# A change to a kernel

A Trainium2 kernel in Tile. Each change is traced through the code before it is run; then its result is given, and at the end why.

## The inputs

From the reference program:

~~~python
D_MODEL = 1024
BATCH = 1
SEQ = 256
DEPTH = 2
CHUNK = 64
Q_BLOCK = 128
SSD_HEADS = 16
SSD_HEAD_DIM = 64
SSD_INNER = SSD_HEADS * SSD_HEAD_DIM
SSD_GROUPS = 2
SSD_STATE = 128
SSD_CONV = 4
SSD_CONV_DIM = SSD_INNER + 2 * SSD_GROUPS * SSD_STATE
SB_HEADS = 8
SB_HEAD_DIM = 64
SB_WIDTH = SB_HEADS * SB_HEAD_DIM
MLA_HEADS = 8
MLA_Q_RANK = 256
MLA_KV_RANK = 128
MLA_NOPE = 64
MLA_ROPE = 32
MLA_V = 64
ROPE_THETA = 10000.0
FOX_HEADS = 8
FOX_HEAD_DIM = 64
FOX_WIDTH = FOX_HEADS * FOX_HEAD_DIM
EVEN_IN = SSD_INNER + SSD_CONV_DIM + SSD_HEADS + 3 * SB_WIDTH
EVEN_OUT = SSD_INNER + SB_WIDTH
ODD_IN = MLA_Q_RANK + MLA_KV_RANK + MLA_ROPE + 3 * FOX_WIDTH + FOX_HEADS
ODD_OUT = MLA_HEADS * MLA_V + FOX_WIDTH
MOE_GROUPS = 4
MOE_EXPERTS_PER_GROUP = 4
MOE_EXPERTS = MOE_GROUPS * MOE_EXPERTS_PER_GROUP
MOE_TOP_K = 2
MOE_FF = 256
DEEPNORM_ALPHA = (2.0 * DEPTH) ** 0.25
DEEPNORM_BETA = (8.0 * DEPTH) ** -0.25
LN_EPS = 1e-5
RMS_EPS = 1e-6
N_EVEN = (DEPTH + 1) // 2
def setup_inputs(seed=0):
    out = dict(first_inputs(seed))
    for name, value in second_inputs(seed + 1).items():
        if name != "x":
            out[name + "_2"] = value
    return out
def setup_inputs(seed=0):
    import zlib
    import numpy as np
    out = dict(_drawn_inputs(seed))
    spreads = {}
    factors = {'ev_d_skip': 6.202,
     'ev_norm_g': 2.96,
     'od_q_norm_g': 8.0,
     'od_kv_norm_g': 8.0,
     'moe_b_group': 8.0,
     'moe_b_expert': 4.306,
     'l1_da_q_norm_2': 3.183,
     'l1_da_k_norm_2': 3.714,
     'l1_da_lambda_q1_2': 2.964,
     'l1_da_lambda_q2_2': 3.185,
     'l1_da_subln_2': 3.279,
     'l1_moe_norm_2': 3.969}
    for name, (base, spread) in spreads.items():
        noise = np.random.default_rng([zlib.crc32(name.encode()), seed]).standard_normal(out[name].shape)
        drawn = base * np.exp(spread * noise) if base else spread * noise
        out[name] = __import__('jax').numpy.asarray(drawn.astype(out[name].dtype))
    for name, factor in factors.items():
        out[name] = (out[name] * factor).astype(out[name].dtype)
    return out
~~~

## The kernel

This version passes the check below. Parts that the changes do not touch are left out, as marked.

~~~python
import math
from contextlib import ExitStack, contextmanager, nullcontext
import numpy as np
import concourse.bass as bass
import concourse.tile as tile
from concourse import mybir
from concourse.bass import ds
from concourse._compat import with_exitstack
F32 = mybir.dt.float32
F32R = mybir.dt.float32r
BF = mybir.dt.bfloat16
I32 = mybir.dt.int32
AF = mybir.ActivationFunctionType
OP = mybir.AluOpType
AX = mybir.AxisListType
P = 128
D = 1024
S = 256
ALPHA = 4.0 ** 0.25
NEG = -1e30
CAP1 = 64
CAP2 = 128
SMALL = 5
SEQ = (0, 5, 1, 2, 6, 3, 4, 7)
LAMBDA_INIT = 0.8 - 0.6 * math.exp(-0.3)
WBUFS = dict(raw=5, wx=7)
PBUFS = dict(acc=3, tp=2, ms=2, av=1)
SPLIT = 2
AHEAD = 100
FA, FB = 0, 4
W1, WG, W2 = 20, 0, 16
FC, FD = 4, 7
DTC = 3
W0, FH = 8, 2
WP, WQ = 0, 2
H1, H2 = 0, 1
MID = 0
HB = 2
W3 = 8
XL = 1
PRE = "t4/t2/t1/t0"
ORDER = "ACDF"
BUFS = {
    "even": dict(t8=3, t4=7, t2=6, t1=2, t0=2, tz=16),
    "odd": dict(t8=4, t4=5, t2=5, t1=2, t0=6, tz=16),
    "moe1": dict(t8=3, t4=3, t2=5, t1=3, t0=4, tz=16, hz=4, beside=1),
    "sg": dict(t8=6, t4=2, t2=4, t1=1, t0=3, tz=8),
    "ffn": dict(t8=7, t4=0, t2=4, t1=1, t0=1, tz=16),
    "diff": dict(t8=0, t4=7, t2=8, t1=4, t0=8, tz=24, hd=8, acc=3, av=1),
    "moe2": dict(t8=1, t4=0, t2=5, t1=3, t0=4, tz=16, hh=7, hl=7, more=2, beside=1),
}
def two_pi_pieces():
    rest, pieces = 2.0 * math.pi, []
    for _ in range(3):
        e = math.floor(math.log2(rest))
        q = 2.0 ** (e - 7)
        piece = math.floor(rest / q) * q
        pieces.append(piece)
        rest -= piece
    pieces.append(float(np.float32(rest)))
    return pieces
class Fused:
    def __init__(self, ctx, tc, A):
        self.tc, self.nc, self.A = tc, tc.nc, A
        self.cp = ctx.enter_context(tc.tile_pool(name="consts", bufs=1))
        self.xp = ctx.enter_context(tc.tile_pool(name="xs", bufs=2))
        self.pp = ctx.enter_context(tc.tile_pool(name="psum", bufs=1, space=bass.MemoryType.PSUM))
        self.wp = ctx.enter_context(tc.tile_pool(name="weights", bufs=1))
        self.hp = ctx.enter_context(tc.tile_pool(name="inputs", bufs=1))
# ... lines 70 to 76 left out
    def phase(self, name):
        self.bufs = {**WBUFS, **PBUFS, **BUFS[name]}
        with self.tc.tile_pool(name=self.name(name), bufs=1, reuse_waits="tile") as self.ap:
            for tag in PRE.split("/") if PRE and name == "moe1" else ():
                self.T([P, {"t0": 128, "t1": 256, "t2": 512, "t4": 1024, "tz": 32}[tag]], tag=tag)
            yield
    def X(self):
        return self.xp.tile([P, 2, D], F32, name=self.name("x"), tag="x")
    def name(self, s="t"):
        self.n += 1
        return f"{s}_{self.n}"
    def T(self, shape, dtype=F32, tag=None, name=None):
        size = int(np.prod(shape[1:])) * (2 if dtype == BF else 4)
        if tag is None:
            tag = next(t for t, b in (("tz", 128), ("t0", 512), ("t1", 1024), ("t2", 2048), ("t4", 4096), ("t8", 8192)) if size <= b)
        return self.ap.tile(shape, dtype, name=self.name(tag), tag=tag, bufs=self.bufs[tag])
    def HL(self, shape, dtype=F32R):
        return self.hp.tile(shape, dtype, name=self.name("hl"), tag="hl", bufs=2)
    def PS(self, shape, tag, dtype=F32):
        return self.pp.tile(shape, dtype, name=self.name(tag), tag=tag, bufs=PBUFS[tag])
    def C(self, shape, dtype=F32):
        n = self.name("c")
        return self.cp.tile(shape, dtype, name=n, tag=n)
    def selector(self, h):
        return self.picks[:, h:h + 1].to_broadcast([96, P])
    def rows(self, src, n, width):
        nc = self.nc
        out, rest = self.T([96, width], BF), self.T([n, width])
        nc.vector.memset(out, 0.0)
        nc.vector.tensor_copy(out[0:n], src)
        self.tt(rest, src, out[0:n], OP.subtract)
        nc.vector.tensor_copy(out[32:32 + n], rest)
        self.tt(rest, rest, out[32:32 + n], OP.subtract)
        nc.vector.tensor_copy(out[64:64 + n], rest)
        return out
    def act(self, out, in_, func=AF.Copy, **kw):
        return self.nc.scalar.activation(out, in_, func, **kw)
    def tt(self, out, a, b, op):
        return self.nc.vector.tensor_tensor(out, a, b, op=op)
    def ts(self, out, a, s1, s2, op0, op1=None):
        if op1 is None:
            self.nc.vector.tensor_scalar(out, a, s1, s2, op0=op0)
        else:
            self.nc.vector.tensor_scalar(out, a, s1, s2, op0=op0, op1=op1)
    def stt(self, out, a, s, b, op0, op1, **kw):
        return self.nc.vector.scalar_tensor_tensor(out, a, s, b, op0=op0, op1=op1, **kw)
    def mm(self, out, lhsT, rhs, start, stop, **kw):
        return self.nc.tensor.matmul(out, lhsT, rhs, start=start, stop=stop, **kw)
    def mm3(self, out, h, l, wh, wl, start, stop):
        self.mm(out, h, wh, start, False)
        self.mm(out, h, wl, False, False)
        self.mm(out, l, wh, False, stop)
    def awake(self, ps, n):
        for _ in range(n):
            self.mm(ps, self.ident_bf, self.ident_bf[:, None, :].to_broadcast([P, 4, P]), True, True)
    def small_dma(self, out, in_):
        self.nc.gpsimd.dma_start(out, in_)
    def constants(self):
        nc, A = self.nc, self.A
        tmp = ExitStack()
        tp = tmp.enter_context(self.tc.tile_pool(name="setup", bufs=1))
        jp = tp.tile([P, P], I32, name="jp")
# ... lines 139 to 169 left out
        slots = tp.tile([P, P], F32, name="slots")
        ji = tp.tile([P, P], I32, name="ji")
# ... lines 172 to 175 left out
        self.before = {}
        for n in (4, 8):
            ij = tp.tile([P, n, n], I32, name=f"ij{n}")
# ... lines 179 to 186 left out
        nc, A = self.nc, self.A
        def row(ap, n):
            t = self.C([P, n])
            nc.sync.dma_start(t, ap.partition_broadcast(P))
            return t
# ... lines 192 to 202 left out
        rows, at = self.T([64, P]), 0
# ... lines 204 to 211 left out
        def turn():
            ps = self.PS([P, 64], "tp")
            self.nc.tensor.transpose(ps, rows, self.ident[0:64, 0:64])
            self.nc.vector.tensor_copy(cols, ps)
        return turn
    def gcol(self, n, k):
        i, c = self.col[n]
        return self.cols[i][:, c + k:c + k + 1]
    def halved(self, m, n):
        wx = self.wp.tile([P, 2, m, n], F32R, name=self.name("wx"), tag="wx", bufs=WBUFS["wx"])
        return wx[:, 0], wx[:, 1]
    def whole(self, *shape):
        more = self.bufs.get("more", 0)
        n, self.wholes = sum(WBUFS.values()) + more, self.wholes + 1
        if self.wholes % n < WBUFS["raw"]:
            tag = "raw"
        else:
            tag = "more" if self.wholes % n < WBUFS["raw"] + more else "wx"
        return self.piece("whole", [P, *shape], tag)
    def piece(self, name, shape, tag):
        if tag == "more":
            return self.ap.tile(shape, F32, name=self.name(name), tag=tag, bufs=self.bufs[tag])
        return self.wp.tile(shape, F32, name=self.name(name), tag=tag, bufs=WBUFS[tag])
    def slab(self, src, k, n):
        nc = self.nc
        self.raws += 1
        at = self.raws % (WBUFS["raw"] + self.bufs.get("more", 0))
        raw = self.piece("raw", [P, k, n], "raw" if at < WBUFS["raw"] else "more")
        nc.sync.dma_start(raw, src)
        m = k // SPLIT if k % SPLIT == 0 else k
        hs, ls = [], []
        for a in range(0, k, m):
            h, l = self.halved(m, n)
            hold = self.holds.pop(0) if self.holds else None
            with self.tc.issue_after(hold.ins) if hold else nullcontext():
                nc.scalar.copy(h, raw[:, a:a + m])
            fence = self.fences.pop(0) if self.fences else None
            with self.tc.issue_after(fence.ins) if fence else nullcontext():
                self.tt(l, raw[:, a:a + m], h.bitcast(F32), OP.subtract)
            hs += [h[:, i] for i in range(m)]
            ls += [l[:, i] for i in range(m)]
        return hs, ls
    def lone(self, src, k, n):
        raw = self.T([P, k, n], tag="t4")
        self.nc.sync.dma_start(raw, src)
        h, l = (self.T([P, k, n], F32R, tag="t4") for _ in range(2))
        self.split(h, l, raw)
        return [h[:, i] for i in range(k)], [l[:, i] for i in range(k)]
    def kslab(self, w, k0, nk, c0, n):
        return self.slab(w[k0 * P:(k0 + nk) * P, c0:c0 + n].rearrange("(k p) c -> p k c", p=P), nk, n)
    def split(self, h, l, src, scale=None):
        if scale is None:
            self.upper_part = self.nc.scalar.copy(h, src)
            return self.tt(l, src, h.bitcast(F32), OP.subtract)
        else:
            self.upper_part = self.act(h, src, AF.Copy, scale=scale)
            return self.stt(l, src, scale, h.bitcast(F32), OP.mult, OP.subtract)
    def transpose_split(self, x, nkb, gain=None, tag=None, early=False):
        if early:
            h, l = (self.HL([P, nkb, S]) for _ in range(2))
        else:
            h, l = (self.T([P, nkb, S], F32R, tag=tag) for _ in range(2))
        for t in range(2):
            with self.tc.high_priority(AHEAD) if t == 0 and early else nullcontext():
                self.transpose_tokens(x, t, h, l, nkb, gain)
        return h, l
    def transpose_tokens(self, x, t, h, l, nkb, gain):
        s = slice(t * P, (t + 1) * P)
        for k in range(0, nkb, 4):
            n = min(4, nkb - k)
            ps = self.PS([P, 4, P], "tp")
            for a in range(n):
                self.moved = self.nc.tensor.transpose(ps[:, a], x[:, t, (k + a) * P:(k + a + 1) * P], self.ident)
            if gain is None:
                self.turned = self.split(h[:, k:k + n, s], l[:, k:k + n, s], ps[:, 0:n])
            else:
                for a in range(n):
                    self.turned = self.split(h[:, k + a, s], l[:, k + a, s], ps[:, a], self.gcol(gain, 0 if gain == "subln" else k + a))
    def blocks(self, h, l):
        return [(h[:, k], l[:, k]) for k in range(h.shape[1])]
    def gemm_x(self, xs, w, c0, n, evac, tag="acc", late=0):
        pieces = [(hl[a:a + 4], k0 + a) for hl, k0 in xs for a in range(0, len(hl), 4)]
        ps = [self.PS([P, n], tag) for _ in range(2)]
        def part(t, i, wh, wl):
            hl = pieces[i][0]
            s = slice(t * P, (t + 1) * P)
            for k, (h, l) in enumerate(hl):
                self.mm3(ps[t], h[:, s], l[:, s], wh[k], wl[k], i == 0 and k == 0, i == len(pieces) - 1 and k == len(hl) - 1)
        held = []
        for i, (hl, k0) in enumerate(pieces):
            held.append((i, *self.kslab(w, k0, len(hl), c0, n)))
            if i < len(pieces) - late:
                for t in range(2):
                    part(t, *held[-1])
                held.pop()
        for t in range(2):
            for piece in held:
                part(t, *piece)
            evac(t, ps[t])
    def gemm_w(self, h, l, nkb, w, c0, n, evac, tag="acc"):
        wh, wl = self.kslab(w, 0, nkb, c0, n)
        ps = self.PS([P, n // P, S], tag)
        for b in range(n // P):
            for k in range(nkb):
                s = slice(b * P, (b + 1) * P)
                self.mm(ps[:, b], wh[k][:, s], h[:, k], k == 0, False)
                self.mm(ps[:, b], wl[k][:, s], h[:, k], False, False)
                self.mm(ps[:, b], wh[k][:, s], l[:, k], False, k == nkb - 1)
        evac(ps)
    def rstd(self, var, eps, scale, n=2):
        v = self.T([P, n])
        self.ts(v, var, scale, eps, OP.mult, OP.add)
        r = self.T([P, n])
        self.nc.gpsimd.tensor_tensor(r, v, self.rsq[:, 0:n], op=OP.pow)
        return r
    def rstd_log(self, var, eps, scale, shape):
        v, r, u, o = (self.T(shape) for _ in range(4))
        self.ts(v, var, scale, eps, OP.mult, OP.add)
        self.act(r, v, AF.Ln)
        self.act(r, r, AF.Exp, scale=-0.5)
        self.stt(u, r, -0.5, v, OP.mult, OP.mult)
        self.tt(u, u, r, OP.mult)
        self.stt(o, u, 1.5, r, OP.add, OP.mult)
        return o
    def rms_scale(self, x, width, eps, scratch=None):
        ss = self.T([P, 2])
        for t in range(2):
            junk = self.T([P, width]) if scratch is None else scratch[:, t]
            self.act(junk, x[:, t], AF.Square, accum_out=ss[:, t:t + 1])
        return self.rstd(ss, eps, 1.0 / width)
    def norm_rows(self, n, layer):
        rows = self.T([P, 2, D])
        for i, a in enumerate("gb"):
            self.small_dma(rows[:, i], self.A[f"{n}_{a}"][layer].partition_broadcast(P))
        return rows
    def layer_norm(self, r, rows):
        nc = self.nc
        grow, brow = rows[:, 0], rows[:, 1]
        for t in range(2):
            st, mv = self.T([P, 2, 6]), self.T([P, 2])
            for c in range(2):
                nc.vector.bn_stats(st[:, c], r[:, t, c * 512:(c + 1) * 512])
            nc.vector.bn_aggr(mv, st)
            rs = self.rstd(mv[:, 1:2], 1e-5, 1.0, 1)
            half = [slice(c * 512, (c + 1) * 512) for c in range(2)]
            for c in half:
                self.stt(r[:, t, c], r[:, t, c], mv[:, 0:1], grow[:, c], OP.subtract, OP.mult)
            for c in half:
                last = self.stt(r[:, t, c], r[:, t, c], rs, brow[:, c], OP.mult, OP.add)
        self.fences = [None] * 2 + [last] * 4
        return r
    def exp_and_log(self):
        self.tc.keep_in_program_order(self.nc.scalar.preload_act_table_set("natural_log_exp_and_others"))
    def softplus(self, x, n, out):
        a, e, w, l = (self.T([P, n]) for _ in range(4))
        self.ts(a, x, -1.0, None, OP.mult)
        self.tt(a, a, x, OP.max)
        self.act(e, a, AF.Exp, scale=-1.0)
        self.act(l, e, AF.Ln, bias=1.0)
        self.ts(w, e, 1.0, None, OP.add)
        d, q = self.T([P, n]), self.T([P, n])
        self.ts(d, w, 1.0, None, OP.subtract)
        self.ts(q, d, 1e-30, None, OP.max)
        self.nc.vector.reciprocal(q, q)
        self.tt(q, q, e, OP.mult)
        self.tt(l, l, q, OP.mult)
        self.stt(d, d, 0.0, e, OP.is_equal, OP.mult)
        self.tt(l, l, d, OP.add)
        self.stt(out, x, 0.0, l, OP.max, OP.add)
    def even_mixer(self, x):
        nc, A = self.nc, self.A
        w = A["ev_w_in"][0]
        turn = self.columns(nc.scalar, (("conv_w", A["ev_conv_w"][0].rearrange("j c -> (j c)")), ("conv_b", A["ev_conv_b"][0])))
        h, l = self.transpose_split(x, 8, early=True)
        self.fences, self.holds = [self.turned] * FH, [self.upper_part] * FH
        with self.tc.issue_after(self.moved.ins):
            self.awake(self.PS([P, 512], "av"), W0)
        xsT = self.T([P, 8, S])
        bcT = self.T([P, 4, S])
        out = [xsT[:, b] if b < 8 else bcT[:, b - 8] for b in range(12)]
        def convolve(c):
            def conv(ps):
                if c == 0:
                    turn()
                for a in range(2):
                    b, t = 2 * c + a, out[2 * c + a]
                    self.upper_part = self.act(t, ps[:, a], AF.Identity, scale=self.gcol("conv_w", 36 + b), bias=self.gcol("conv_b", b))
                    for j in range(3):
                        o = 3 - j
                        self.turned = self.stt(t[:, o:], ps[:, a, 0:S - o], self.gcol("conv_w", 12 * j + b), t[:, o:], OP.mult, OP.add)
            self.gemm_w(h, l, 8, w, 1024 + 256 * c, 256, conv)
        for c in range(DTC):
# ... lines 404 to 407 left out
        raw = self.T([P, 2, 16])
# ... lines 409 to 555 left out
    def out_proj(self, xs, w, x, r, alpha):
        for c in range(2):
            s = slice(512 * c, 512 * c + 512)
            self.gemm_x(xs, w, 512 * c, 512,
                        lambda t, ps: self.stt(r[:, t, s], x[:, t, s], alpha, ps, OP.mult, OP.add), late=2 * c)
    def ranks(self, rank, lg, sets, n):
        nc = self.nc
        shape = [P, sets, n, n]
        gt, ge = self.T(shape), self.T(shape)
        other, own = lg[:, :, None, :].to_broadcast(shape), lg[:, :, :, None].to_broadcast(shape)
        self.tt(gt, other, own, OP.is_gt)
        self.tt(ge, other, own, OP.is_ge)
        flat = [P, sets, n * n]
        mask = self.before[n].rearrange("p i j -> p (i j)")[:, None, :].to_broadcast(flat)
        nc.vector.copy_predicated(gt.rearrange("p s i j -> p s (i j)"), mask, ge.rearrange("p s i j -> p s (i j)"))
        nc.vector.tensor_reduce(rank, gt, AX.X, OP.add)
    def narrow(self, *ws, queue=None):
        n, at = sum(w.shape[1] for w in ws), 0
        raw, wc = self.C([P, 8, n]), self.C([P, 8, 2 * n], F32R)
        for w in ws:
            (queue or self.nc.gpsimd).dma_start(raw[:, :, at:at + w.shape[1]], w.rearrange("(k p) c -> p k c", p=P))
            at += w.shape[1]
        return raw, wc
    def small_proj(self, h, l, wc, out, bias=None):
        raw, wc = wc
# ... lines 581 to 596 left out
    def columns_of(self, *ws):
        n, at = sum(w.shape[1] for w in ws), 0
        wc = self.C([P, 8, n])
        for w in ws:
            self.nc.sync.dma_start(wc[:, :, at:at + w.shape[1]], w.rearrange("(k p) c -> p k c", p=P))
            at += w.shape[1]
        return wc
    def logits(self, x, w, choose, bias=None, parts=True):
        th, tl = (self.T([P, 2, D], F32R) if parts else None for _ in range(2))
        n = w.shape[2]
        out, xT = self.T([P, 2, n]), self.HL([P, 8, S], F32)
        def half(t, c):
            if parts:
                self.split(th[:, t, c:c + 512], tl[:, t, c:c + 512], x[:, t, c:c + 512])
# ... lines 611 to 630 left out
    def places(self, chosen, ne, counts=False):
        ps = self.PS([P, 2 + counts, ne], "ms")
        self.mm(ps[:, 0], self.ordered_bf, chosen[:, 0], True, True)
        self.mm(ps[:, 1], self.ones_bf, chosen[:, 0], True, False)
        self.placed = self.mm(ps[:, 1], self.ordered_bf, chosen[:, 1], False, True)
        if counts:
            self.mm(ps[:, 2], self.ones_bf, chosen[:, 0], True, False)
            self.placed = self.mm(ps[:, 2], self.ones_bf, chosen[:, 1], False, True)
        return ps
    def beyond(self, pos, gate, cap, ne):
        nc = self.nc
        over = self.T([P, 2, ne])
        limit = 1000.0 + cap - 0.5 if cap else 0.0
        self.stt(over, pos, limit, gate, OP.is_ge, OP.mult)
        far = self.T([P, 1])
        nc.vector.tensor_reduce(far, pos, AX.XY, OP.max)
        pf = self.PS([1, P], "ms")
        nc.tensor.transpose(pf, far, self.ident)
        cnt = self.T([1, 1])
        nc.vector.tensor_reduce(cnt, pf, AX.X, OP.max)
        ci = self.T([1, 1], I32)
        self.ts(ci, cnt, 0.5 - limit, 0.0, OP.add, OP.max)
        return over, ci
    def moe1(self, x, layer):
        nc, A = self.nc, self.A
        r = self.X()
        E = 16
        rank, gsel, chosen = self.T([P, 2, 5, 4]), self.T([P, 2, 4]), self.T([P, 2, 4, 4], BF)
        def choose(t, lg):
            self.ranks(rank[:, t], lg.rearrange("p (s i) -> p s i", i=4), 5, 4)
            self.ts(gsel[:, t], rank[:, t, 0], 0.5, None, OP.is_lt)
            self.stt(chosen[:, t], rank[:, t, 1:5], 1.5, gsel[:, t, :, None].to_broadcast([P, 4, 4]), OP.is_lt, OP.mult)
# ... lines 663 to 668 left out
        def one_hot(q, pos):
            return self.tt(oh[:, :, q:q + 4], self.slots_k[:, None, None, 0:CAP1].to_broadcast([P, 2, 4, CAP1]),
                           pos[:, :, q:q + 4, None].to_broadcast([P, 2, 4, CAP1]), OP.is_equal)
        one_hot(0, found)
        nc.vector.tensor_copy(pos, found)
        psr = [self.PS([P, 512], a) for a in ("acc", "acc", "acc", "av")]
# ... lines 675 to 679 left out
        order = ExitStack()
        order.enter_context(self.tc.manual_schedule(engines={mybir.EngineType.PE}))
        xgs = {}
        def gather(q, k):
            if k == 0:
                xgs[q] = self.HL([P, 8, 4, CAP1], F32)
            ps = self.PS([P, 4, CAP1], "ms" if q == 0 and k % 2 else "tp")
            for i, p in enumerate((th, tl)):
                for t in range(2):
                    self.mm(ps, p[:, t, k * P:(k + 1) * P], oh[:, t, 4 * q:4 * q + 4], i == 0 and t == 0, i == 1 and t == 1)
            if k % 2:
                nc.vector.tensor_copy(xgs[q][:, k], ps)
            else:
                nc.scalar.copy(xgs[q][:, k], ps)
        ohp = oh.rearrange("p t (q j) c -> p t q (j c)", j=2)
        beside = self.T([P, 2, P + 2 * E], F32R, tag="beside")
        def turn(p):
            ps = self.PS([P, 2, P + 2 * E], "tp")
            for t in range(2):
                self.mm(ps[:, t], ohp[:, t, p], beside[:, t], True, True)
            gcol = self.T([P, 1])
            for j in range(2):
                r = slice(64 * j, 64 * j + 64)
                nc.vector.tensor_reduce(gcol[r], ps[r, :, P + 2 * p + j::E], AX.XY, OP.add)
            oht = self.T([P, 2, P], F32R)
            nc.scalar.copy(oht, ps[:, :, 0:P])
            return gcol, oht.rearrange("p t c -> p (t c)")
        def up(p, a, ps):
            ws = []
            for j in range(2):
                w = self.whole(4, 2, 256)
                for i, n in enumerate(("moe_w_gate", "moe_w_up")):
                    nc.sync.dma_start(w[:, :, i], A[n][layer, 2 * p + j, 512 * a:512 * a + 512].rearrange("(k p) c -> p k c", p=P))
                ws.append(w)
            for k in range(4):
                for j in range(2):
                    self.mm(ps[64 * j:64 * j + 64], xgs[p // 2][:, 4 * a + k, 2 * (p % 2) + j], ws[j][:, k],
                            a == 0 and k == 0, a == 1 and k == 3)
        def product(ps):
            hid = self.T([P, 256])
            self.act(hid, ps[:, 0], AF.Silu)
            self.tt(hid, hid, ps[:, 1], OP.mult)
            return hid
        def fold(hid):
            ps, hs = self.PS([P, 2, P], "tp"), self.T([P, 2, P])
            for f in range(2):
                nc.tensor.transpose(ps[:, f], hid[:, f * P:(f + 1) * P], self.ident)
            nc.scalar.copy(hs, ps)
            return hs
        def down(p, hs, gcol):
            ws, parts = [], []
            for j in range(2):
                ws.append(self.whole(2, D))
                nc.sync.dma_start(ws[j], A["moe_w_down"][layer, 2 * p + j].rearrange("(k p) c -> p k c", p=P))
            for c in range(2):
                ps = self.PS([P, 512], "tp")
                for f in range(2):
                    for j in range(2):
                        r = slice(64 * j, 64 * j + 64)
                        self.mm(ps[r], hs[:, f, r], ws[j][:, f, 512 * c:512 * c + 512], f == 0, f == 1)
                yh, yl = self.T([P, 512], F32R), self.T([P, 512], F32R)
                self.split(yh, yl, ps, gcol)
                parts.append((yh, yl))
            return parts
        def scatter(p, oht, parts):
            for t in range(2):
                o = oht[:, t * P:(t + 1) * P]
                for c, (yh, yl) in enumerate(parts):
                    self.mm(psr[2 * t + c], o, yh, p == 0, False)
                    self.mm(psr[2 * t + c], o, yl, False, p == E // 2 - 1)
        for k in range(8):
            gather(0, k)
        one_hot(4, pos)
        mx, ex = self.T([P, 10, 1]), self.T([P, 10, 4])
        nc.vector.tensor_reduce(mx, sets, AX.X, OP.max)
        self.tt(ex, sets, mx.to_broadcast([P, 10, 4]), OP.subtract)
        self.act(ex, ex, AF.Exp)
        ev = ex.rearrange("p (t s) i -> p t s i", t=2)
        two = self.T([P, 2, 4, 4])
        for t in range(2):
            self.stt(two[:, t], rank[:, t, 1:5], 1.5, ev[:, t, 1:5], OP.is_lt, OP.mult)
        den, gs = self.T([P, 2, 4]), self.T([P, 2, 1])
        nc.vector.tensor_reduce(den, two, AX.X, OP.add)
# ... lines 763 to 768 left out
        gate = gate.rearrange("p t g i -> p t (g i)")
        nc.scalar.copy(beside[:, :, 0:P], self.ident[:, None, :].to_broadcast([P, 2, P]))
        self.split(beside[:, :, P:P + E], beside[:, :, P + E:], gate)
        one_hot(8, pos)
        one_hot(12, pos)
        hid, later = None, None
        for p in range(E // 2 + 1):
            more = p < E // 2
            ahead = iter([(p // 2 + 1, 4 * (p % 2) + k) for k in range(4)] if p < 6 else [])
            def some(at):
                for _ in range(ORDER.count(at) if at else 4):
                    for i in ahead:
                        gather(*i)
                        break
# ... lines 783 to 786 left out
            if p:
                hs = fold(hid)
            if later:
                scatter(*later)
                later = None
                some("B")
            if more:
                back = turn(p)
                some("C")
                up(p, 1, psu)
                some("D")
                hid = product(psu)
            if p:
                later = (p - 1, given[1], down(p - 1, hs, given[0]))
            some("")
            given = back
            if p == 1:
                over, cnt = self.beyond(pos, gate, CAP1, E)
            if p == 6:
                rows = self.norm_rows("ln2", layer)
        scatter(*later)
        order.close()
        for t in range(2):
            for c in range(2):
                s = slice(512 * c, 512 * c + 512)
                self.stt(r[:, t, s], x[:, t, s], ALPHA, psr[2 * t + c], OP.mult, OP.add)
        with self.overflow(self.lone, cnt, lambda: self.transpose_split(x, 8, early=True), over, r, E, 256, A["moe_w_gate"][layer], A["moe_w_up"][layer], A["moe_w_down"][layer]):
            pass
        return self.layer_norm(r, rows)
    @contextmanager
    def overflow(self, load, cnt, inputs, over, r, ne, ff, wg, wu, wd):
        nc, tc = self.nc, self.tc
        n = nc.values_load(cnt, min_val=0, max_val=S)
        with tc.If(n > 0):
            hT, lT = inputs()
            with tc.For_i(0, ne) as e:
                g = self.T([P, 2])
                for t in range(2):
                    nc.vector.tensor_copy(g[:, t:t + 1], over[:, t, ds(e, 1)])
                with tc.For_i(0, ff // P) as c:
                    pair = []
                    for w in (wg, wu):
                        src = w[ds(e, 1), :, ds(c * P, P)].rearrange("o (k p) c -> p (o k) c", p=P)
                        h, l = load(src, 8, P)
                        ps = self.PS([P, S], "ms")
                        for k in range(8):
                            self.mm(ps, h[k], hT[:, k], k == 0, False)
                            self.mm(ps, l[k], hT[:, k], False, False)
                            self.mm(ps, h[k], lT[:, k], False, k == 7)
                        pair.append(ps)
                    hid = self.T([P, S])
                    self.act(hid, pair[0], AF.Silu)
                    self.tt(hid, hid, pair[1], OP.mult)
                    hh, hl = self.T([P, S], F32R), self.T([P, S], F32R)
                    self.split(hh, hl, hid)
                    h, l = load(wd[ds(e, 1), ds(c * P, P), :].rearrange("o p d -> p o d"), 1, D)
                    for t in range(2):
                        for a in range(2):
                            s = slice(512 * a, 512 * a + 512)
                            ps = self.PS([P, 512], "tp")
                            self.mm3(ps, hh[:, t * P:(t + 1) * P], hl[:, t * P:(t + 1) * P], h[0][:, s], l[0][:, s], True, True)
                            self.stt(r[:, t, s], ps, g[:, t:t + 1], r[:, t, s], OP.mult, OP.add)
            yield
    def masked(self, ps, n, mask, stop=False):
        return self.mm(ps[:, :, n - P:n], self.ident_bf, mask[:, None, :].to_broadcast([P, 2, P]), True, stop, skip_group_check=True)
    def more(self, ps, lhsT, rhs, stop=False):
        return self.mm(ps, lhsT, rhs, False, stop, skip_group_check=True)
    def softmax(self, ps, nh, ns, scale):
        nc = self.nc
        mx = self.T([P, nh])
        nc.vector.tensor_reduce(mx, ps, AX.X, OP.max)
        self.ts(mx, mx, -scale, None, OP.mult)
        e, s = self.T([P, nh, ns]), self.T([P, nh])
        for i in range(nh):
            self.act(e[:, i], ps[:, i], AF.Exp, scale=scale, bias=mx[:, i:i + 1], accum_out=s[:, i:i + 1])
        nc.vector.reciprocal(s, s)
        return e, s
    def probs_T(self, p0, p1):
        ps = self.PS([P, 384], "tp")
        self.nc.tensor.transpose(ps[:, 0:128], p0, self.ident)
        self.nc.tensor.transpose(ps[:, 128:256], p1[:, 0:128], self.ident)
        self.nc.tensor.transpose(ps[:, 256:384], p1[:, 128:256], self.ident)
        pT = self.T([P, 384])
        self.nc.scalar.copy(pT, ps)
        return pT
    def rope(self, x1, x2, cos, sin, shape):
        a, b, c, d = (self.T(shape) for _ in range(4))
        self.tt(a, x1, cos, OP.mult)
        self.tt(b, x2, sin, OP.mult)
        self.tt(c, x2, cos, OP.mult)
        self.tt(d, x1, sin, OP.mult)
        self.tt(x1, a, b, OP.subtract)
        self.tt(x2, c, d, OP.add)
    def odd_mixer(self, x):
        nc, A = self.nc, self.A
        w = A["od_w_in"][0]
        h, l = self.transpose_split(x, 8, early=True)
        cs = self.T([P, 2, 2, 16])
        self.small_dma(cs, A["mla_rope"].rearrange("(t p) i c -> p t i c", p=P))
# ... lines 886 to 917 left out
            def kv(t, ps, c=c):
                p = ps.rearrange("p (h d) -> p h d", d=P)
                nc.scalar.copy(km[:, t, 4 * c:4 * c + 4, 0:64], p[:, :, 0:64])
                nc.vector.tensor_copy(vm[:, t, 4 * c:4 * c + 4], p[:, :, 64:128])
# ... lines 922 to 935 left out
        def mla_score(sets):
            for ps, t, n, pair in sets:
                self.masked(ps, n, self.chunk_bf)
            for ps, t, n, pair in sets:
                for j, hd in enumerate(pair):
                    self.more(ps[:, j], qT[0:96, hd, t * P:(t + 1) * P], kT[0:96, hd, 0:n], j == 1)
        def fox_score(sets):
            for ps, t, n, pair in sets:
                self.masked(ps, n, self.causal_bf)
                for j, hd in enumerate(pair):
                    last = self.more(ps[:, j], self.selector(hd), nfh[:, 0:n])
            with self.tc.issue_after(last.ins):
                for j in range(2):
                    for ps, t, n, pair in sets:
                        hd = pair[j]
                        r = slice(64 * (hd % 2), 64 * (hd % 2) + 64)
                        self.more(ps[:, j], fq[r, hd // 2, t * P:(t + 1) * P], fk[r, hd // 2, 0:n], j == 1)
        def attend(sets, score, scale, v, o):
            pT = {}
            steps = [(t, n, pair) for t, n in ((0, P), (1, S)) for pair in sets]
# ... lines 956 to 985 left out
    def token_scale(self, x):
        nc = self.nc
        ms = self.T([P, 2])
        for t in range(2):
            st, mv = (self.hp.tile(z, F32, name=self.name("st"), tag=f"st{len(z)}", bufs=2) for z in ([P, 2, 6], [P, 2]))
            for c in range(2):
                nc.vector.bn_stats(st[:, c], x[:, t, c * 512:(c + 1) * 512])
            nc.vector.bn_aggr(mv, st)
            self.stt(ms[:, t:t + 1], mv[:, 0:1], mv[:, 0:1], mv[:, 1:2], OP.mult, OP.add)
        return self.rstd(ms, 1e-6, 1.0)
    def token_row(self, col):
        ps = self.PS([P, S], "ms")
        for t in range(2):
            self.mm(ps[:, t * P:(t + 1) * P], col[:, t:t + 1].to_broadcast([P, P]), self.ident, True, True)
        row = self.T([P, S])
        self.nc.scalar.copy(row, ps)
        return row[:, None, :].to_broadcast([P, 2, S])
    def normed(self, x):
        y, rs = self.T([P, 2, D]), self.token_scale(x)
        for t in range(2):
            self.ts(y[:, t], x[:, t], rs[:, t:t + 1], None, OP.mult)
        return y
    def spatial_mixer(self, x):
        nc, A = self.nc, self.A
# ... lines 1010 to 1030 left out
            def ev(t, ps, c=c):
                s = slice(512 * c, 512 * c + 512)
                self.act(v[t][:, s], ps, AF.Gelu_apprx_tanh, scale=rx[:, t:t + 1])
                junk = self.T([P, 512])
                self.act(junk, v[t][:, s], AF.Square, accum_out=ss[:, t, c:c + 1])
# ... lines 1036 to 1062 left out
    def dense_ffn(self, x):
        A = self.A
# ... lines 1065 to 1084 left out
        nc, A = self.nc, self.A
# ... lines 1086 to 1110 left out
        self.act(cos, ang, AF.Sin, scale=0.5)
# ... lines 1112 to 1122 left out
    def diff_attention(self, x):
        nc, A = self.nc, self.A
# ... lines 1125 to 1134 left out
            def ev(t, ps):
                p = ps.rearrange("p (h d) -> p h d", d=64)
                self.tt(o[:, t], p, gains[i][:, None, :].to_broadcast([P, 8, 64]), OP.mult)
                sq = self.T([P, 8, 64])
                self.act(sq, p, AF.Square)
                nc.vector.tensor_reduce(ss[:, t], sq, AX.X, OP.add)
# ... lines 1141 to 1147 left out
        def turned(o):
            oT = self.T([P, 4, S])
            f = o.rearrange("p t h d -> p t (h d)")
            for b in range(0, 4, 2):
                ps = self.PS([P, 2, S], "tp")
                for j in range(2):
                    for t in range(2):
                        nc.tensor.transpose(ps[:, j, t * P:(t + 1) * P], f[:, t, (b + j) * P:(b + j + 1) * P], self.ident)
                nc.scalar.copy(oT[:, b:b + 2], ps)
            return oT
        def inputs(c):
            q, rq = project(0, c)
            k, rk = project(1, c)
            self.tt(k, k, rk[:, :, :, None].to_broadcast([P, 2, 8, 64]), OP.mult)
            return turned(q), rq, turned(k)
        def values(c):
            v = self.T([P, 2, 512])
            self.gemm_x([(self.blocks(h, l), 0)], w, 2048 + 512 * c, 512,
                        lambda t, ps: self.act(v[:, t], ps, AF.Copy, scale=rx[:, t:t + 1]))
            return v
        def weights(qT, rq, kT, hp):
            es = []
            for t, n in ((0, P), (1, S)):
                pair = [self.PS([P, 2, n], "ms") for _ in range(2)]
                for ps in pair:
                    last = self.masked(ps, n, self.causal_bf)
                with self.tc.issue_after(last.ins):
                    for j in range(2):
                        for c, ps in enumerate(pair):
                            r = slice(64 * c, 64 * c + 64)
                            self.more(ps[:, j], qT[r, hp + j, t * P:(t + 1) * P], kT[r, hp + j, 0:n], j == 1)
                for c, ps in enumerate(pair):
                    rows = rq[:, t].rearrange("p (h c) -> p h c", c=2)[:, hp:hp + 2, c]
                    mx = self.T([P, 2])
                    nc.vector.tensor_reduce(mx, ps, AX.X, OP.max)
                    self.stt(mx, mx, -1.0, rows, OP.mult, OP.mult)
                    e, s = self.T([P, 2, n]), self.T([P, 2])
                    for j in range(2):
                        self.act(e[:, j], ps[:, j], AF.Exp, scale=rows[:, j:j + 1], bias=mx[:, j:j + 1], accum_out=s[:, j:j + 1])
                    es.append((e, s))
            probs, inv = [], self.T([P, 2, 2])
            for t in range(2):
                (e0, s0), (e1, s1) = es[2 * t:2 * t + 2]
                nc.vector.reciprocal(s1, s1)
                ratio = self.T([P, 2])
                self.stt(ratio, s1, neg_lam, s0, OP.mult, OP.mult)
                nc.vector.reciprocal(inv[:, t], s0)
                for j in range(2):
                    self.stt(e0[:, j], e1[:, j], ratio[:, j:j + 1], e0[:, j], OP.mult, OP.add)
                probs.append(e0)
            return probs, inv
        def attend(probs, v, hp):
            pso = self.PS([P, 2, 2, P], ("av", "ms")[hp // 2])
            for j in range(2):
                pT = self.probs_T(*(e[:, j] for e in probs))
                vh = slice((hp + j) * P, (hp + j) * P + P)
                self.mm(pso[:, 0, j], pT[:, 0:128], v[:, 0, vh], True, True)
                self.mm(pso[:, 1, j], pT[:, 128:256], v[:, 0, vh], True, False)
                self.mm(pso[:, 1, j], pT[:, 256:384], v[:, 1, vh], False, True)
            return pso
        def finish(pso, inv):
            o, sq, ss, inv2 = self.T([P, 2, 2, P]), self.T([P, 2, 2, P]), self.T([P, 2, 2]), self.T([P, 2, 2])
            self.tt(inv2, inv, inv, OP.mult)
            self.act(sq, pso, AF.Square)
            nc.vector.tensor_reduce(ss, sq, AX.X, OP.add)
            self.tt(ss, ss, inv2, OP.mult)
            rs = self.rstd_log(ss, 1e-6, 1.0 / P, [P, 2, 2])
            self.tt(inv2, inv, rs, OP.mult)
            self.tt(o, pso, inv2[:, :, :, None].to_broadcast([P, 2, 2, P]), OP.mult)
            return self.blocks(*self.transpose_split(o.rearrange("p t h d -> p t (h d)"), 2, "subln", "hd"))
        heads = []
        for c in range(2):
            given = inputs(c)
            both = [weights(*given, hp) for hp in (0, 2)]
            v = values(c)
            outs = [attend(probs, v, hp) for hp, (probs, _) in zip((0, 2), both)]
            for pso, (_, inv) in zip(outs, both):
                heads += finish(pso, inv)
        r = self.X()
        self.out_proj([(heads, 0)], A["l1_da_w_out_2"], x, r, 1.0)
        return r
    def moe2(self, x, out):
        nc, A = self.nc, self.A
        E, FF = 8, 3584
        names = "l1_moe_w_gate_2", "l1_moe_w_up_2", "l1_moe_w_down_2"
        self.wholes = self.raws = -1
        lg, rank, chosen = self.T([P, 2, 8]), self.T([P, 2, 8]), self.T([P, 2, 8], BF)
        def choose(t, lg):
            self.ranks(rank[:, t:t + 1], lg[:, None], 1, 8)
            self.ts(chosen[:, t], rank[:, t], 1.5, None, OP.is_lt)
        raw, _, _ = self.logits(x, self.rt2_w, choose, parts=False)
        rx = self.token_scale(x)
        found, slot = self.places(chosen, E, True), self.T([P, 2, E])
        oh = self.T([P, 2, E, CAP2], F32R)
        def one_hot(p, n, at):
            if p < SMALL:
                return self.tt(oh[:, :, p:p + n], self.slots_k[:, None, None, :].to_broadcast([P, 2, n, CAP2]),
                               at.to_broadcast([P, 2, n, CAP2]), OP.is_equal)
            for i in range(n):
                o = oh[:, :, p + i].rearrange("p t (j c) -> p t j c", c=CAP1)
                self.tt(o, self.slots_k[:, None, None, 0:CAP1].to_broadcast([P, 2, 2, CAP1]),
                        at[:, :, i:i + 1].to_broadcast([P, 2, 2, CAP1]), OP.is_equal)
# ... lines 1250 to 1254 left out
        ohf = oh.bitcast(F32)
        psr = [self.PS([P, 512], a) for a in ("acc", "acc", "acc", "av")]
        order = ExitStack()
        order.enter_context(self.tc.manual_schedule(engines={mybir.EngineType.PE}))
        inputs, known = {}, {}
        self.awake(psr[3], W2)
        with self.tc.issue_after(self.placed.ins):
            self.awake(psr[3], WQ)
        def gather(p, k):
            if k == 0:
                xp = self.HL([P, 2, 8, CAP2])
                inputs[p] = xp[:, 0], xp[:, 1]
            xH, xL = inputs[p]
            ps = self.PS([P, CAP2], "ms" if p == 0 and k % 2 else "tp")
            for t in range(2):
                self.mm(ps, x[:, t, k * P:(k + 1) * P], ohf[:, t, p], t == 0, t == 1)
            last = self.split(xH[:, k], xL[:, k], ps, self.gcol("l1_moe", k))
            if p == 0:
                self.awake(psr[3], WG)
            return last
        def gather_small(p, k):
            if k == 0:
                inputs[p] = self.xp.tile([P, 8, E - p, CAP1], F32, name=self.name("xg"), tag="x")
            ps = self.PS([P, E - p, CAP1], "tp")
            for t in range(2):
                self.mm(ps, x[:, t, k * P:(k + 1) * P], ohf[:, t, p:E, 0:CAP1], t == 0, t == 1)
            self.act(inputs[p][:, k], ps, AF.Copy, scale=self.gcol("l1_moe", k))
        def source(p, i, k0, nk, c0, n):
            w = A[names[i]][0:1] if p == 0 else A[names[i]][ds(known[p], 1)]
            return w[:, k0 * P:(k0 + nk) * P, c0:c0 + n].rearrange("o (k p) c -> p (o k) c", p=P)
        def up(p, c, i):
            xH, xL = inputs[p]
            ps = self.PS([P, 512], "ms")
            for a in range(2):
                wh, wl = self.slab(source(p, i, 4 * a, 4, 512 * c, 512), 4, 512)
                if a == MID:
                    while middle:
                        middle.pop(0)()
                for k in range(4):
                    self.mm3(ps, xH[:, 4 * a + k], xL[:, 4 * a + k], wh[k], wl[k],
                             a == 0 and k == 0, a == 1 and k == 3)
            return ps
        def up_small(p, c):
# ... lines 1298 to 1309 left out
            return ps
        def turn(hid, hids):
            ps = self.PS([P, 4, P], "tp")
            for i in range(4):
                nc.tensor.transpose(ps[:, i], hid[:, i * P:(i + 1) * P], self.ident)
            hh, hl = self.T([P, 4, P], F32R, tag="hh"), self.T([P, 4, P], F32R, tag="hl")
            self.split(hh, hl, ps)
            hids.append((hh, hl))
        def turn_small(hid, hids):
            ps = self.PS([P, 4, CAP1], "tp")
            for i in range(4):
                nc.tensor.transpose(ps[:, i], hid[64:128, i * P:(i + 1) * P], self.ident[64:128, 64:128])
            hids.append(self.T([P, 4, CAP1], tag="hh"))
            nc.scalar.copy(hids[-1], ps)
        def scatter(first, last, c, oht, yh, yl):
            for t in range(2):
                s = oht[:, t * P:(t + 1) * P]
                self.mm(psr[2 * t + c], s, yh, first, False)
                self.mm(psr[2 * t + c], s, yl, False, last)
        def scatter_small(first, last, oht, yh, yl):
            for t in range(2):
                for y in (yh, yl):
                    for c in range(2):
                        r = slice(64 * c, 64 * c + 64)
                        self.mm(psr[2 * t + c], oht[r, t * P:(t + 1) * P], y[r], first and y is yh, last and y is yl)
        beside = self.T([P, 2, P + 2 * E + 2], F32R, tag="beside")
        def columns(p, scol=None):
            ps = self.PS([P, 2, P + 2 * E + 2], "tp")
            for t in range(2):
                self.mm(ps[:, t], oh[:, t, p], beside[:, t], True, True)
            gcol, oht = self.T([P, 1]), self.T([P, 2, P], F32R)
            if scol is not None:
                nc.vector.tensor_reduce(scol, ps[:, :, P + 2 * E:], AX.XY, OP.add)
            nc.vector.tensor_reduce(gcol, ps[:, :, P + p:P + 2 * E:E], AX.XY, OP.add)
            nc.scalar.copy(oht, ps[:, :, 0:P])
            return gcol, oht.rearrange("p t c -> p (t c)")
        later, middle = [], []
        def catch_up():
            while later:
                f, args = later.pop(0)
                f(*args)
# ... lines 1351 to 1353 left out
        for at, p in enumerate(SEQ):
# ... lines 1355 to 1358 left out
            def some():
                for f, args in ahead:
                    f(*args)
                    break
# ... lines 1363 to 1396 left out
                    def by_place(v):
                        o, m = self.T([P, 2, E]), self.T([P, 2, E, E])
                        self.tt(m, v[:, :, None, :].to_broadcast([P, 2, E, E]), to[:, None].to_broadcast([P, 2, E, E]), OP.mult)
                        nc.vector.tensor_reduce(o, m, AX.X, OP.add)
                        return o
# ... lines 1402 to 1471 left out
def host_constants():
    freq = np.float32(10000.0) ** (-(np.arange(0, 32, 2, dtype=np.float32) / np.float32(32)))
    ang = np.arange(S, dtype=np.float32)[:, None] * freq.astype(np.float32)[None, :]
    rope = np.stack([np.cos(ang), np.sin(ang)], 1).astype(np.float32)
    f2 = np.float32(1.0) / (np.float32(500000.0) ** (np.arange(0, 16, 2, dtype=np.float32) / np.float32(16)))
    return {"mla_rope": rope, "rope_freq": f2.astype(np.float32)}
_HOST = host_constants()
# ... lines 1479 to 1482 left out
    for layer, mixer in enumerate((k.even_mixer, k.odd_mixer)):
# ... lines 1484 to 1492 left out
_INS = [
# ... lines 1494 to 1505 left out
_OUTS = [((1, S, D), 'float32')]
def kernel(**inputs):
# ... lines 1508 to 1511 left out
    arrays, A = {}, {}
    given = {n: np.ascontiguousarray(inputs[n]) for n in _INS}
    given.update(_HOST)
    for name, a in given.items():
        arrays[f"in_{name}_dram"] = a
        A[name] = nc.dram_tensor(f"in_{name}_dram", a.shape, mybir.dt.from_np(a.dtype), kind="ExternalInput").ap()
    outs = []
    for i, (shape, dtype) in enumerate(_OUTS):
        outs.append(nc.dram_tensor(f"out_{i}_dram", shape, mybir.dt.from_np(np.dtype(dtype)), kind="ExternalOutput").ap())
# ... lines 1521 to 1525 left out
~~~

## The check

Each version is built for the chip and then run in the instruction-level simulator with its race detector on. The run must end, and the outputs must be finite and agree with the reference within bounds. A version can fail by a data race, a semaphore race, a deadlock, NaN or inf, wrong values, a read of memory that it has not written, or a refusal by the build. The simulator fills memory that was never written with NaN and refuses most reads of bytes that still belong to an earlier tile. Tile gives a tile its slot at its first write; tiles of one tag take their slots in the order in which the code first writes them, while other ready work may be reordered; a deadlock over slots is found when the kernel is built.

## Change 1, to the kernel above

~~~diff
--- before.py
+++ after.py
@@ -43,7 +43,7 @@
 BUFS = {
     "even": dict(t8=3, t4=7, t2=6, t1=2, t0=2, tz=16),
     "odd": dict(t8=4, t4=5, t2=5, t1=2, t0=6, tz=16),
-    "moe1": dict(t8=3, t4=3, t2=5, t1=3, t0=4, tz=16, hz=4, beside=1),
+    "moe1": dict(t8=3, t4=3, t2=5, t1=3, t0=4, tz=16, hz=4, beside=1, ov=3, lo=1),
     "sg": dict(t8=6, t4=2, t2=4, t1=1, t0=3, tz=8),
     "ffn": dict(t8=7, t4=0, t2=4, t1=1, t0=1, tz=16),
     "diff": dict(t8=0, t4=7, t2=8, t1=4, t0=8, tz=24, hd=8, acc=3, av=1),
@@ -266,11 +266,11 @@
         else:
             self.upper_part = self.act(h, src, AF.Copy, scale=scale)
             return self.stt(l, src, scale, h.bitcast(F32), OP.mult, OP.subtract)
-    def transpose_split(self, x, nkb, gain=None, tag=None, early=False):
+    def transpose_split(self, x, nkb, gain=None, tags=(None, None), early=False):
         if early:
             h, l = (self.HL([P, nkb, S]) for _ in range(2))
         else:
-            h, l = (self.T([P, nkb, S], F32R, tag=tag) for _ in range(2))
+            h, l = (self.T([P, nkb, S], F32R, tag=tag) for tag in tags)
         for t in range(2):
             with self.tc.high_priority(AHEAD) if t == 0 and early else nullcontext():
                 self.transpose_tokens(x, t, h, l, nkb, gain)
@@ -356,7 +356,6 @@
             half = [slice(c * 512, (c + 1) * 512) for c in range(2)]
             for c in half:
                 self.stt(r[:, t, c], r[:, t, c], mv[:, 0:1], grow[:, c], OP.subtract, OP.mult)
-            for c in half:
                 last = self.stt(r[:, t, c], r[:, t, c], rs, brow[:, c], OP.mult, OP.add)
         self.fences = [None] * 2 + [last] * 4
         return r
@@ -742,9 +741,9 @@
                 parts.append((yh, yl))
             return parts
         def scatter(p, oht, parts):
-            for t in range(2):
-                o = oht[:, t * P:(t + 1) * P]
-                for c, (yh, yl) in enumerate(parts):
+            for c, (yh, yl) in enumerate(parts):
+                for t in range(2):
+                    o = oht[:, t * P:(t + 1) * P]
                     self.mm(psr[2 * t + c], o, yh, p == 0, False)
                     self.mm(psr[2 * t + c], o, yl, False, p == E // 2 - 1)
         for k in range(8):
@@ -802,16 +801,21 @@
             given = back
             if p == 1:
                 over, cnt = self.beyond(pos, gate, CAP1, E)
+            if p == 3:
+                for t in range(2):
+                    self.act(r[:, t], x[:, t], AF.Copy, scale=ALPHA)
             if p == 6:
                 rows = self.norm_rows("ln2", layer)
+                order.close()
+                with self.overflow(self.lone, cnt, lambda: self.transpose_split(x, 8, tags=("t8", "lo")), over, r, E, 256, A["moe_w_gate"][layer], A["moe_w_up"][layer], A["moe_w_down"][layer]):
+                    pass
+                order.enter_context(self.tc.manual_schedule(engines={mybir.EngineType.PE}))
         scatter(*later)
         order.close()
         for t in range(2):
             for c in range(2):
                 s = slice(512 * c, 512 * c + 512)
-                self.stt(r[:, t, s], x[:, t, s], ALPHA, psr[2 * t + c], OP.mult, OP.add)
-        with self.overflow(self.lone, cnt, lambda: self.transpose_split(x, 8, early=True), over, r, E, 256, A["moe_w_gate"][layer], A["moe_w_up"][layer], A["moe_w_down"][layer]):
-            pass
+                self.tt(r[:, t, s], r[:, t, s], psr[2 * t + c], OP.add)
         return self.layer_norm(r, rows)
     @contextmanager
     def overflow(self, load, cnt, inputs, over, r, ne, ff, wg, wu, wd):
@@ -834,10 +838,11 @@
                             self.mm(ps, l[k], hT[:, k], False, False)
                             self.mm(ps, h[k], lT[:, k], False, k == 7)
                         pair.append(ps)
-                    hid = self.T([P, S])
+                    tag = "ov" if "ov" in self.bufs else None
+                    hid = self.T([P, S], tag=tag)
                     self.act(hid, pair[0], AF.Silu)
                     self.tt(hid, hid, pair[1], OP.mult)
-                    hh, hl = self.T([P, S], F32R), self.T([P, S], F32R)
+                    hh, hl = self.T([P, S], F32R, tag=tag), self.T([P, S], F32R, tag=tag)
                     self.split(hh, hl, hid)
                     h, l = load(wd[ds(e, 1), ds(c * P, P), :].rearrange("o p d -> p o d"), 1, D)
                     for t in range(2):
@@ -1214,7 +1219,7 @@
             rs = self.rstd_log(ss, 1e-6, 1.0 / P, [P, 2, 2])
             self.tt(inv2, inv, rs, OP.mult)
             self.tt(o, pso, inv2[:, :, :, None].to_broadcast([P, 2, 2, P]), OP.mult)
-            return self.blocks(*self.transpose_split(o.rearrange("p t h d -> p t (h d)"), 2, "subln", "hd"))
+            return self.blocks(*self.transpose_split(o.rearrange("p t h d -> p t (h d)"), 2, "subln", ("hd", "hd")))
         heads = []
         for c in range(2):
             given = inputs(c)
~~~

### Trace

1. Hunks in order.
 - `BUFS["moe1"]` gains `ov=3, lo=1`, two new SBUF tags in that phase's pool.
 - `transpose_split` takes a pair `tags` in place of `tag`, so h and l may use different tags.
 - `layer_norm` runs both `stt` calls for one half before the next half.
 - `scatter` runs c outside and t inside, over the four `psr` banks.
 - In the p loop, `r` is seeded with `ALPHA*x` at p=3. At p=6 the PE schedule is closed, the overflow runs, and the schedule is reopened. The last `stt` becomes a `tt` add, and the old overflow call goes.
 - `overflow` gives hid, hh and hl the tag `ov` where the phase has it.
 - `finish` passes `("hd", "hd")`.

2. Tags. `[P, 8, S]` F32R is 8·256·4 = 8192 bytes, so `lo` adds 8 KiB. `[P, S]` is 1024 bytes, so `ov` adds 3 KiB. The phase was 24 + 12 + 10 + 3 + 2 + 2 KiB plus `beside` (2·160·4 = 1280 bytes), about 54.25 KiB, and becomes about 65.25. The even phase asks for 24 + 28 + 12 + 2 + 1 + 2 = 69 KiB, and `phase` opens its pool in a `with`. A phase of 69 KiB already fits beside the same permanent pools, so the growth fits.

3. `tags=(None, None)` gives two T calls with tag None for default callers, as before. `early=True` still takes HL. The only printed caller that passed a tag is `finish`, and it is changed to a pair. Callers in the omitted parts of `spatial_mixer` and `dense_ffn` cannot be read.

4. `layer_norm`: for t=0, c=0 the first `stt` writes `r[:, 0, 0:512]` and the second reads and writes that same half with `rs` and `brow`. c=1 touches 512:1024. The mean and variance come from `mv`, already complete. Each element sees the same two operations in the same order. `last` is still the c=1 instruction of t=1. The back-to-back read after write on VectorE needs a wait, as the Trainium skill's VectorE page states; these are ordinary tracked tiles, so the framework emits it.

5. `scatter` at p=0: the order is now psr[0] yh (start), psr[0] yl, psr[2] yh, psr[2] yl, then psr[1] and psr[3]. Does one start clear another group's bits? Each psr is `[P, 512]` F32, one 2 KiB bank. The Trainium skill's PSUM page confines the clear to the bank written, so p=0 starts four separate banks. At p=7 the yl matmul stops each. The sums are unchanged.

6. Seed: `self.act(r[:, t], x[:, t], AF.Copy, scale=ALPHA)` writes both halves of `r`, 1024 columns each, before anything reads them. It also moves the first write of `r` from the end to p=3. Is a slot of tag `x` free? There are two: x holds one, and the previous generation, read by the mixer that produced x, holds the other. moe1's gathered inputs use HL, not tag `x`. The slot therefore needs no release from later code. Copy is a plain function present in every table set, so Silu and Exp placement is not hurt.

7. Value: before, r = ALPHA·x + psr, then overflow added `ps*g`. Now r = ALPHA·x, overflow adds, then `self.tt(r, r, psr, OP.add)`. If n is 0 the block is skipped and r still holds the seed. Only rounding order differs. The final `tt` has one PSUM input and an SBUF output, which is legal on VectorE.

8. State at the p=6 insertion. `later = (5, given[1], down(5,...))` is pending, with oht(5) in `t1` and four yh/yl tiles of 2048 bytes in `t2`. `given = back` keeps oht(6) in `t1`, and hid(6), `[P, 256]`, is also in `t1`. That fills all three `t1` slots, and the consumers come after the If. Would the overflow's hid, hh, hl deadlock on `t1`? They use `ov`, three slots for three tiles per trip, so they ask for none. The line `tag = "ov" if "ov" in self.bufs else None` closes this.

9. `t8`, three slots. `th` and `tl` (`[P, 2, D]`, 8192 bytes) and `oh` appear to fill them; the allocation line of `oh` is left out, but 2·16·64·4 is 8192. At p=6, `rows` needs one and the overflow's h another. `ahead` is (p//2+1, ...) for p<6: p=0 gathers (1, 0..3), p=3 gathers (2, 4..7), p=5 gathers (3, 4..7). `some("")` drains the remainder each trip. So `th` and `tl` have their last reads at p=5, and `oh` stays for turn(7). `rows` and h take the two freed slots, and l takes `lo`. No wait points past the If.

10. `t4`: lone takes raw, h and l, three slots, and every load is consumed by its matmuls before the next needs slots, as it was at the old place. HL holds xgs[2] and xgs[3] around p=6, with xgs[3] needed at p=7; the new call avoids HL, which would have been stuck. `tz`: `g` takes small slots, and beside the old location only gcol(6) is extra, while gcol(5) died in down(5). With 16 slots, and temporaries such as mx and den already past, this leaves room.

11. PSUM: the overflow uses `ms` for `pair` (two) and `tp` (two). Is a tile of these open across the If? psu(6), whose allocation is left out, has been read by `product`. The tiles of turn(6), fold(5) and down(5) have been copied out. psr occupies three `acc` and one `av`, and the overflow uses neither tag. Its starts are in other banks, so psr's half-finished sums keep their bits until scatter(5) at p=7.

12. Schedule control: `order.close()` leaves the ExitStack empty and reusable, and `enter_context` puts in a fresh manual schedule for p=7, p=8 and the last scatter. `order.close()` afterwards closes it. The If therefore runs outside the manual order as before. Everything it follows completes without a later instruction, by steps 8 to 11, so the block boundary makes no cycle.

13. Names and producers: `over` and `cnt` come from p=1, five trips before use. `x` lives on. `transpose_split` sets `self.turned` inside the If, as it did before; `lone` uses neither holds nor fences. `lo` and `ov` are first written inside the block: h and l in full (k blocks 0..7, tokens 0 and 1) before the matmuls, and hid by Silu before `tt`. If the block is skipped nobody outside reads them. moe2 has no `ov`, so it takes None and keeps `t1`.

14. Weighing: no fault was found. The riskiest access is h in `t8` in the middle of the loop beside `rows` and the still-needed `oh`; `if p < 6 else []` closes it, since it ends the reads of `th` and `tl`. What remains is doubt about the omitted callers and about new tags first written under an If. The forecast is a pass.

Verdict before the run: it passes the check (chance of passing: 80 in 100).

### Result

The version passed the check. It also gave the right result on a Trainium2 chip.

## Why change 1 passed

A near version deadlocked:

~~~text
DeadlockException: Deadlock detected!
Tile t8_448_2668 (needed by I-2667, BassTileConditionalBlock from kernel.py::824) is waiting for a slot of tag 't8' of pool 'moe1_246' (bufs=3); only 2 of that tag's slots are held (by t8_271_1898, t8_447_2649), but this control-flow block can't start until as many are free as its body uses.
Tile wx_522_3012 (needed by I-3013, InstTensorCopy from kernel.py::247) is waiting for a slot of tag 'wx' of pool 'weights' (bufs=7); all of that tag's slots are held by whole_475_2826, whole_481_2858, whole_482_2861, whole_484_2875, whole_485_2877, whole_494_2910, whole_495_2912.
[cut]
~~~

From that version to this one:

~~~diff
--- before.py
+++ after.py
@@ -44,5 +44,5 @@
     "even": dict(t8=3, t4=7, t2=6, t1=2, t0=2, tz=16),
     "odd": dict(t8=4, t4=5, t2=5, t1=2, t0=6, tz=16),
-    "moe1": dict(t8=3, t4=3, t2=5, t1=3, t0=4, tz=16, hz=4, beside=1, ov=3),
+    "moe1": dict(t8=3, t4=3, t2=5, t1=3, t0=4, tz=16, hz=4, beside=1, ov=3, lo=1),
     "sg": dict(t8=6, t4=2, t2=4, t1=1, t0=3, tz=8),
     "ffn": dict(t8=7, t4=0, t2=4, t1=1, t0=1, tz=16),
@@ -267,9 +267,9 @@
             self.upper_part = self.act(h, src, AF.Copy, scale=scale)
             return self.stt(l, src, scale, h.bitcast(F32), OP.mult, OP.subtract)
-    def transpose_split(self, x, nkb, gain=None, tag=None, early=False):
+    def transpose_split(self, x, nkb, gain=None, tags=(None, None), early=False):
         if early:
             h, l = (self.HL([P, nkb, S]) for _ in range(2))
         else:
-            h, l = (self.T([P, nkb, S], F32R, tag=tag) for _ in range(2))
+            h, l = (self.T([P, nkb, S], F32R, tag=tag) for tag in tags)
         for t in range(2):
             with self.tc.high_priority(AHEAD) if t == 0 and early else nullcontext():
@@ -808,5 +808,5 @@
                 rows = self.norm_rows("ln2", layer)
                 order.close()
-                with self.overflow(self.lone, cnt, lambda: self.transpose_split(x, 8, tag="t8"), over, r, E, 256, A["moe_w_gate"][layer], A["moe_w_up"][layer], A["moe_w_down"][layer]):
+                with self.overflow(self.lone, cnt, lambda: self.transpose_split(x, 8, tags=("t8", "lo")), over, r, E, 256, A["moe_w_gate"][layer], A["moe_w_up"][layer], A["moe_w_down"][layer]):
                     pass
                 order.enter_context(self.tc.manual_schedule(engines={mybir.EngineType.PE}))
@@ -1220,5 +1220,5 @@
             self.tt(inv2, inv, rs, OP.mult)
             self.tt(o, pso, inv2[:, :, :, None].to_broadcast([P, 2, 2, P]), OP.mult)
-            return self.blocks(*self.transpose_split(o.rearrange("p t h d -> p t (h d)"), 2, "subln", "hd"))
+            return self.blocks(*self.transpose_split(o.rearrange("p t h d -> p t (h d)"), 2, "subln", ("hd", "hd")))
         heads = []
         for c in range(2):
~~~

The likeliest break was slots of tag `t8` at the overflow block, now opened at p=6 between `rows` and turn(7). `t8` has three slots of 8192 bytes. `rows` is first written just before the block, and `ohp` is still read by turn(7) after it. `th` and `tl` make their last reads in gather at p=5, since `ahead` is empty from p=6. One `t8` slot is therefore free.

`tags=("t8", "lo")` with `lo=1` makes the body ask for one `t8` slot, so the block can start.

The near version used `tag="t8"` for both h and l. Its message gives the deciding rule: a control-flow block "can't start until as many are free as its body uses". It names `t8_271_1898` and `t8_447_2649` as holders (likely `oh` and `rows`), so one slot was free for two tiles. `oh` waits for turn(7), which stands after the block, and `rows` waits for `layer_norm`: a cycle.

The `wx` line is likely a consequence. The `whole` tiles listed have higher ids than the block I-2667, so their readers likely stand behind it.

The rule comes from the message, the counts from the code. The near version never became a program. This version also gave the right result on the chip.

The trace in hindsight. Step 9 decided it: it counted three `t8` slots, kept `oh` until turn(7), gave the two freed slots to `rows` and h, and put l in `lo`. The near message confirms that two were held.

Step 10 is loose: "HL holds xgs[2] and xgs[3] around p=6". By `xgs[p // 2]`, xgs[2] is last read at p=5, so at the block only xgs[3] is still needed. Its conclusion stands, since the early form asks for two HL slots and there are two.

Step 9's size of `oh`, step 11's psu and step 3's unseen callers rested on left-out lines. Step 12 took the reopened manual schedule on trust. The pass settles those doubts for this build, along with new tags first written under an If.

To carry over. When a conditional block moves into a loop, take each tag of which, as with `t8` here, the body uses only new tiles and no more of them than the tag has slots: count the tiles still read after the block, and compare the slots left with all that its body uses, because by the message the block starts only when that many are free.
